# A change to a kernel

A Trainium2 kernel in raw Bass. Each change is traced through the code before it is run; then its result is given, and at the end why.

## The inputs

From the reference program:

~~~python
D_MODEL = 1024
BATCH = 1
SEQ = 512
DEPTH = 2
DEC_BATCH = 8
DEC_SEQ = 1
PAST_LEN = 2048
PAGE_SIZE = 128
N_EVEN = (DEPTH + 1) // 2
N_ODD = DEPTH // 2
HG_HEADS = 4
HG_DK = 128
HG_DV = 128
HG_CHUNK = 64
MLA_HEADS = 4
Q_LORA = 384
KV_LORA = 256
NOPE_DIM = 128
ROPE_DIM = 64
V_DIM = 128
ROPE_THETA = 10000.0
MLA_SCALE = (NOPE_DIM + ROPE_DIM) ** -0.5
Q_BLOCK = 128
CONV_DIM = D_MODEL
CONV_WIDTH = 31
PEER_HEADS = 8
N_KEYS = 128
N_EXPERTS = N_KEYS * N_KEYS
PEER_DK = 256
PEER_HALF = PEER_DK // 2
PEER_TOPK = 16
PEER_BLOCK = 256
DN_ALPHA = (2 * DEPTH) ** 0.25
DN_BETA = (8 * DEPTH) ** -0.25
LN_EPS = 1e-5
RMS_EPS = 1e-6
HG_QK_W = HG_HEADS * HG_DK
HG_V_W = HG_HEADS * HG_DV
MIX_IN_SIZES = (HG_QK_W, HG_QK_W, HG_V_W, HG_V_W, Q_LORA, KV_LORA, ROPE_DIM)
MIX_IN = sum(MIX_IN_SIZES)
SPLIT_POINTS = [int(v) for v in np.cumsum(MIX_IN_SIZES)[:-1]]
MIX_OUT = HG_V_W + MLA_HEADS * V_DIM
kernel_name = 'hybrid_hgrn2_mla_conformer_peer_step'
~~~

## The kernel

This version passes the check below. Parts that the changes do not touch are left out, as marked.

~~~python
from contextlib import ExitStack
import concourse.bass as bass
import numpy as np
from concourse import mybir
F32 = mybir.dt.float32
F32R = mybir.dt.float32r
U32 = mybir.dt.uint32
I32 = mybir.dt.int32
ALU = mybir.AluOpType
ACT = mybir.ActivationFunctionType
AX = mybir.AxisListType
P = 128
D = 1024
KC = D // P
TP, TS = 512, 8
T = TP + TS
# ... lines 17 to 22 left out
QL, KVL, ROPE = 384, 256, 64
# ... lines 24 to 28 left out
CW = 31
# ... lines 30 to 37 left out
SCALE = float(128 + ROPE) ** -0.5
# ... lines 39 to 47 left out
PT = TT // QT
BT = 8
FIND, PLAIN, BATCHES = 16, 4, TT // BT
# ... lines 51 to 60 left out
VEC = {}
_at = 0
for _name, _n in (("ln_g00", KC), ("ln_g01", KC), ("ln_g10", KC), ("ln_g11", KC),
                  ("ln_b00", KC), ("ln_b01", KC), ("ln_b10", KC), ("ln_b11", KC),
                  ("b_pw1", 2 * KC), ("b_dw", KC), ("cln_g", KC), ("cln_b", KC), ("b_pw2", KC),
                  ("q_norm", QC), ("kv_norm", CC), ("out_norm", 1), ("lb", 3 * H), ("w_dw", CW * KC)):
# ... lines 67 to 82 left out
        self.eng, self.sem, self.n = eng, sem, 0
# ... lines 84 to 98 left out
    def sb(self, name, shape, dt=F32, align=None):
        if align and self.nc.sbuf_base % align:
            self.sb(name + "_gap", [P, (align - self.nc.sbuf_base % align) // 4])
        return self.ctx.enter_context(self.nc.sbuf_tensor(f"{self.name}_{name}", shape, dt))
    def sem(self, name):
        self.sems.append(self.nc.alloc_semaphore(name=f"{self.name}_{name}"))
        return self.sems[-1]
# ... lines 106 to 118 left out
def load_constants(nc, a, k, arrive):
    with Stage(nc, "load") as s:
        zeroed = s.sem("zeroed")
        filled = s.sem("filled")
        with s.block() as block:
            @block.sync
            def _(sp):
                sp.dma_start(k.ring[:, 0], a["w_mix"][0]).then_inc(arrive.slab[0], 16)
                for c in range(KC):
                    sp.dma_start(k.x[:, c], a["x_t"][:, c]).then_inc(arrive.rows[c], 16)
                sp.dma_start(k.ring[:, 1], a["w_mix"][1]).then_inc(arrive.slab[1], 16)
                sp.dma_start(k.vec[:], a["vecs"]).then_inc(arrive.vec, 16)
            @block.vector
            def _(v):
                v.memset(k.mean_d[:], 1.0 / D)
                v.memset(k.ones[:], 1.0)
            @block.gpsimd
            def _(g):
                g.memset(k.ident[:], 0.0).then_inc(zeroed, 1)
                g.wait_ge(zeroed, 1)
                g.affine_select(out=k.ident[:], in_=k.ident[:], compare_op=ALU.not_equal, fill=1.0, base=0,
                                pattern=[[-1, P]], channel_multiplier=1).then_inc(filled, 1)
                g.iota(k.iota[:], pattern=[[1, P]], base=0, channel_multiplier=0,
                       allow_small_or_imprecise_dtypes=True).then_inc(filled, 1)
                g.wait_ge(filled, 2)
def linear(nc, k, name, w, rhs, out, m, kc, residual=False, bias=None, arrive=None):
    with Stage(nc, name) as s:
# ... lines 146 to 158 left out
        with s.block() as block:
            @block.sync
            def _(sp):
                for b in range(2):
                    sp.sem_inc(landed[b], 16)
                with sp.Fori(0, m // 2 - 1) as i:
                    for b in range(2):
                        wait(sp, slab_split, 2 * i + b + 1)
                        sp.dma_start(slab[:, b], w[bass.ds(2 * i + 2 + b, 1)].rearrange("o p k m -> (o p) k m")
                                     ).then_inc(landed[b], 16)
                if arrive:
                    sp.wait_ge(arrive.vec, 16)
            @block.tensor
            def _(pe):
                with pe.Fori(0, m // 2) as i:
                    for b in range(2):
                        pe.wait_ge(slab_split, 2 * i + b + 1)
                        pe.wait_ge(psum_free, 2 * i + b + 1)
                        for h in range(2):
                            o = k.ps[:, 2 * b + h, 0:TH]
                            for c in range(kc):
                                if b == 0 and h == 0:
                                    pe.wait_ge(rhs_split, c + 1)
                                pe.matmul(o, slab_l[:, b, c], rhs_h[:, c, h, 0:TH], start=(c == 0), stop=False)
                                pe.matmul(o, slab_h[:, b, c], rhs_l[:, c, h, 0:TH], start=False, stop=False)
                                mm = pe.matmul(o, slab_h[:, b, c], rhs_h[:, c, h, 0:TH], start=False, stop=(c == kc - 1))
                        mm.then_inc(summed, 1)
            @block.scalar
            def _(act):
                def high(i, b):
                    act.wait_ge(landed[b], 16 * i + 16)
                    act.activation(slab_h[:, b], slab[:, b], ACT.Copy).then_inc(slab_high, 1)
# ... lines 191 to 193 left out
                for c in range(kc):
                    if arrive:
                        act.wait_ge(arrive.rows[c], 16)
                    act.activation(rhs_h[:, c, :, 0:TH], halves(rhs[:, c]), ACT.Copy).then_inc(rhs_high, 1)
                if residual:
                    act.activation(out[:], k.x[:], ACT.Copy, scale=ALPHA).then_inc(scaled, 1)
# ... lines 200 to 207 left out
            def _(v):
# ... lines 209 to 212 left out
                def collect(i, b):
# ... lines 214 to 216 left out
                    if bias is not None:
                        at = VEC[bias] + 2 * i + b
                        ins = v.scalar_tensor_tensor(o, banks, k.vec[:, bass.ds(at, 1)], o, ALU.add, ALU.add)
# ... lines 220 to 224 left out
                v.sem_inc(psum_free, 2)
# ... lines 226 to 244 left out
def layer_norm(nc, k, name, r, g, b, out, func, ahead=(), store=None):
    with Stage(nc, name) as s:
# ... lines 247 to 262 left out
        with s.block() as block:
            if ahead:
                @block.sync
                def _(sp):
                    load_ahead(sp, ahead, fetched)
            elif store is not None:
                @block.sync
                def _(sp):
                    for h in range(2):
                        for c in range(0, KC, 4):
                            sp.wait_ge(out_ready, KC * h + c + 4)
                            sp.dma_start(store[:, c:c + 4, part[h]], out[:, c:c + 4, part[h]]).then_inc(stored, 16)
                    sp.wait_ge(stored, 16 * 4)
            @block.tensor
            def _(pe):
                for h in range(2):
                    for c in range(KC):
                        mm = pe.matmul(k.ps[:, h, 0:TH], k.mean_d[:], r[:, c, part[h]], start=(c == 0), stop=(c == KC - 1))
                    mm.then_inc(mean_ready, 1)
                for h in range(2):
                    for c in range(KC):
                        if c % 2 == 0:
                            pe.wait_ge(squared, KC // 2 * h + c // 2 + 1)
                        mm = pe.matmul(k.ps[:, 2 + h, 0:TH], k.mean_d[:], sq[:, c, part[h]],
                                       start=(c == 0), stop=(c == KC - 1))
                    mm.then_inc(var_ready, 1)
            @block.vector
            def _(v):
                chain = Chain(v, link)
                def centre(h):
                    v.wait_ge(mean_ready, h + 1)
                    for c in range(0, KC, 2):
                        rh = r[:, c:c + 2, part[h]]
                        v.tensor_tensor(rh, rh, bc(k.ps[:, h, 0:TH], 1, 2), ALU.subtract).then_inc(centred, 1)
                centre(0)
                centre(1)
                for h in range(2):
                    v.wait_ge(var_ready, h + 1)
                    v.tensor_scalar(var[:, part[h]], k.ps[:, 2 + h, 0:TH], LN_EPS, None, ALU.add).then_inc(var_copied, 1)
                    v.wait_ge(rooted, h + 1)
                    inverse_root(chain, var[:, part[h]], rstd[:, part[h]], newton[:, part[h]])
                    for c in range(0, KC, 2):
                        rh = r[:, c:c + 2, part[h]]
                        v.tensor_tensor(rh, rh, bc(rstd[:, part[h]], 1, 2), ALU.mult).then_inc(normed, 1)
            @block.scalar
            def _(act):
                def root(h):
                    act.wait_ge(var_copied, h + 1)
                    act.activation(rstd[:, part[h]], var[:, part[h]], ACT.Sqrt).then_inc(rooted, 1)
                def affine(h, c):
                    act.activation(out[:, c, part[h]], r[:, c, part[h]], func, bias=k.col(b, c), scale=k.col(g, c)
                                   ).then_inc(out_ready, 1)
                for h in range(2):
                    for c in range(0, KC, 2):
                        act.wait_ge(centred, KC // 2 * h + c // 2 + 1)
                        act.activation(sq[:, c:c + 2, part[h]], r[:, c:c + 2, part[h]], ACT.Square).then_inc(squared, 1)
                root(0)
                root(1)
                for h in range(2):
                    for c in range(KC):
                        act.wait_ge(normed, KC // 2 * h + c // 2 + 1)
                        affine(h, c)
class Kept:
    def __init__(self, nc, ctx):
        def sb(name, shape, dt=F32):
            return ctx.enter_context(nc.sbuf_tensor(name, shape, dt))
# ... lines 329 to 332 left out
        self.ident = sb("ident", [P, P])
        self.iota = sb("iota", [P, P])
        self.ring = sb("ring", [P, 2, KC, P])
        self.ps = ctx.enter_context(nc.psum_tensor("ps", [P, 8, 512], F32))
    def col(self, name, j=0):
        at = VEC[name] + j
        return self.vec[:, at:at + 1]
def recurrence(nc, k, a, proj, cat):
    ON_ACT = 5
    with Stage(nc, "rec") as s:
        kk = s.sb("k", [P, H, T])
        pre = s.sb("pre", [P, H, TP])
        fs = s.sb("fs", [P, H, TS])
        suf = s.sb("suf", [P, H, TP])
        kd = s.sb("kd", [P, 2, H, TP])
        qd = s.sb("qd", [P, 2, H, TP])
# ... lines 349 to 365 left out
        cleared = s.sem("cleared")
# ... lines 367 to 385 left out
        with s.block() as block:
            @block.sync
            def _(sp):
                sp.dma_start(masks[:], a["masks"]).then_inc(landed, 16)
                for n in range(TS):
                    sp.dma_start(one[:, n], a["state_hgrn"][n]).then_inc(one_landed, 16)
                for n in range(TS):
                    sp.wait_ge(new_ready, n + 1)
                    sp.dma_start(a["new_hgrn_s"][n], one[:, n]).then_inc(stored, 16)
                    if n == TS // 2:
                        sp.wait_ge(state_ready, NCH)
                        sp.dma_start(a["new_hgrn_p"], states[:, NCH - 1]).then_inc(stored, 16)
                sp.wait_ge(stored, 16 * TS + 16)
            @block.gpsimd
            def _(pool):
                pool.memset(attn[:], 0.0).then_inc(cleared, 1)
                pool.memset(suf[:], 1.0).then_inc(cleared, 1)
                pool.memset(kd[:, 0], 0.0).then_inc(cleared, 1)
                pool.memset(qd[:, 0], 0.0).then_inc(cleared, 1)
                pool.memset(kd[:, 1], 0.0).then_inc(cleared, 1)
            @block.scalar
            def _(act):
                act.wait_ge(lb_m, 1)
                act.activation(lb[:, 0:3], lb[:, 0:3], ACT.Exp).then_inc(lb_e, 1)
                act.activation(pre[:], proj[:, H:2 * H, 0:TP], ACT.Sigmoid)
                act.activation(fs[:], proj[:, H:2 * H, TP:T], ACT.Sigmoid).then_inc(sig, 1)
                act.activation(kk[:], proj[:, H:2 * H], ACT.Sigmoid, scale=-1.0).then_inc(sig, 1)
                for n in range(0, TS, 2):
                    act.wait_ge(v_spread, n + 2)
                    act.activation(spread[:, n:n + 2].rearrange("p n h d -> p n (h d)"), k.ps[:, n:n + 2, :], ACT.Copy
# ... lines 416 to 419 left out
                for n in range(TS):
                    for h in range(H):
                        ins = act.activation(one[:, n, h], one[:, n, h], ACT.Copy, scale=fs[:, h, n:n + 1])
                    ins.then_inc(scaled, 1)
                act.wait_ge(level_read, ON_ACT)
                for level in range(ON_ACT, LEVELS):
# ... lines 426 to 428 left out
                    for b in range(0, CL, 2 * m):
                        rows, cols = slice(b, b + m), slice(b + m, b + 2 * m)
                        new = k.ps[rows, bank:bank + 4, :].rearrange("s h (c t) -> s (h c) t", t=CL)
                        ins = act.activation(attn[rows].rearrange("s h c t -> s (h c) t")[:, :, cols], new[:, :, cols], ACT.Copy)
                    ins.then_inc(act_read, 1)
                act.wait_ge(turned, 2)
                act.activation(kt[:, 2:4].rearrange("s h c d -> s h (c d)"), k.ps[:, 2:4, :], ACT.Copy).then_inc(kt_act, 1)
                for c in range(NCH):
                    act.wait_ge(chunk_ready, c + 1)
                    act.activation(cat[:, 0:H, c * CL:(c + 1) * CL], k.ps[:, 4 + c, :].rearrange("p (h t) -> p h t", h=H), ACT.Copy)
            @block.vector
            def _(v):
# ... lines 441 to 474 left out
                for level in range(1, LEVELS + 1):
                    m = 1 << (level - 1)
                    if level == 2:
                        v.wait_ge(cleared, 5)
# ... lines 479 to 491 left out
                    kdv, kkv, sv, qdv, qv, pv = (z.rearrange("p h (n b) -> p h n b", b=block_of) for z in (
                        kd[:, level % 2], kk[:, :, 0:TP], suf[:], qd[:, level % 2], q[:, :, 0:TP], pre[:]))
# ... lines 494 to 496 left out
                    if level == 1:
                        v.wait_ge(cleared, 1)
# ... lines 499 to 501 left out
                def sample(n):
                    v.wait_ge(spread_read, TS // 2)
                    v.wait_ge(scaled, n + 1)
                    for h in range(H):
                        ins = v.scalar_tensor_tensor(one[:, n, h], spread[:, n, h], kk[:, h, TP + n:TP + n + 1], one[:, n, h],
# ... lines 507 to 528 left out
                v.tensor_copy(cat[:, 0:H, TP:T], k.ps[:, 0, 0:TS * H].rearrange("p (n h) -> p h n", h=H))
            @block.tensor
            def _(pe):
                for h in range(H):
                    mm = pe.transpose(k.ps[0:TS, 0, h * P:(h + 1) * P], proj[:, MIX - H + h, TP:T], k.ident[:])
                mm.then_inc(v_turned, 1)
                for c in range(NCH):
                    for h in range(H):
                        mm = pe.transpose(k.ps[:, 4 + c, h * P:(h + 1) * P], proj[:, MIX - H + h, c * CL:(c + 1) * CL], k.ident[:])
                mm.then_inc(v_turned, 1)
                for n in range(TS):
# ... lines 540 to 543 left out
                    pe.matmul(k.ps[:, n, :], k.ident[0:TS, n:n + 1].broadcast_to([TS, P]), vs[:], start=True, stop=True
# ... lines 545 to 562 left out
                for h in range(H):
                    for c in range(NCH):
                        t = slice(c * CL, (c + 1) * CL)
                        mm = pe.transpose(k.ps[:, h, t], kd[:, 0, h, t], k.ident[:])
# ... lines 567 to 575 left out
                def read_state(n):
                    pe.wait_ge(new_ready, n + 1)
                    for h in range(H):
                        mm = pe.matmul(k.ps[:, 0, n * H + h:n * H + h + 1], one[:, n, h], q[:, h, TP + n:TP + n + 1],
# ... lines 580 to 597 left out
def norms(nc, k, proj, cat, ckv, rstd, ahead):
# ... lines 599 to 601 left out
    with Stage(nc, "norms") as s:
# ... lines 603 to 615 left out
        with s.block() as block:
            @block.sync
            def _(sp):
                load_ahead(sp, ahead, fetched)
            @block.scalar
            def _(act):
                act.activation(sq[:, 0:H], cat[:, 0:H], ACT.Square).then_inc(squared, 1)
                act.activation(sq[:, H:], proj[:, CQ:CQ + QC + CC], ACT.Square).then_inc(squared, 1)
                act.wait_ge(copied, 1)
                act.activation(rstd[:], var[:], ACT.Sqrt).then_inc(rooted, 1)
            @block.tensor
            def _(pe):
                pe.wait_ge(masked, 1)
                pe.wait_ge(squared, 1)
                for h in range(2):
                    for j, n in enumerate(norm_of):
                        if h == 0 and j == H:
                            pe.wait_ge(squared, 2)
                        mm = pe.matmul(k.ps[:, h, 0:TH], mean[:, n], sq[:, j, h * TH:(h + 1) * TH],
                                       start=(j == 0), stop=(j == len(norm_of) - 1))
                mm.then_inc(summed, 1)
                pe.wait_ge(inverse, 1)
                for n in range(H, len(sizes)):
                    for h in range(2):
                        mm = pe.matmul(k.ps[:, 2 * (n % 4) + h, 0:TH], k.ident[:, GP * n:GP * n + 1].broadcast_to([P, P]),
                                       rstd[:, h * TH:(h + 1) * TH], start=True, stop=True)
                    mm.then_inc(spread, 1)
            @block.vector
            def _(v):
                chain = Chain(v, link)
                chain(v.memset(mean[:], 0.0))
                for n, size in enumerate(sizes):
# ... lines 648 to 656 left out
                v.sem_inc(inverse, 1)
                for n in range(H, len(sizes)):
# ... lines 659 to 664 left out
                    for o, x, g, c in pairs:
                        v.scalar_tensor_tensor(halves(o), halves(x), k.col(g, c), root, ALU.mult, ALU.mult)
def latent_queries(nc, k, a, proj, wuq, wuk, qn, qabs, qpe, qodd, kpe, ckv, pages, ct, landed):
    with Stage(nc, "lq") as s:
# ... lines 669 to 682 left out
        with s.block() as block:
            @block.sync
            def _(sp):
                for half in range(2):
                    p = slice(ROPE * half, ROPE * half + ROPE)
                    sp.dma_start(cos[p], a["cos"]).then_inc(tables, 16)
                    sp.dma_start(sin[p], a["sin"]).then_inc(tables, 16)
                    sp.dma_start(plain[p], proj[0:ROPE, 3 * H + QC + CC, :]).then_inc(tables, 16)
                    sp.dma_start(swapped[p], proj[ROPE:P, 3 * H + QC + CC, :]).then_inc(tables, 16)
                sp.dma_start(a["new_lat"], ckv[:]).then_inc(stored, 16)
                fetch_pages(sp, a, pages, ct[0], 0, landed[0], 0)
                fetch_pages(sp, a, pages, ct[1], 1, landed[1], 0)
                sp.wait_ge(k_ready, 1)
                sp.dma_start(a["new_kpe"], kpe[0:ROPE]).then_inc(stored, 16)
                sp.wait_ge(turned, H // 2)
                sp.dma_start(qodd[:], qpe[ROPE:P, :, TP:T]).then_inc(stored, 16)
                sp.wait_ge(stored, 48)
            @block.gpsimd
            def _(pool):
                for n in range(2):
                    fetch_pages(pool, a, pages, ct[n], n, landed[2 + n], 1)
            @block.tensor
            def _(pe):
# ... lines 706 to 715 left out
                for pair in range(H // 2):
                    for sw in range(2):
                        pe.wait_ge(free, n - 1)
                        at = H * P + sw * H * ROPE + pair * P
                        for b in range(2):
                            for c in range(QC):
                                mm = pe.matmul(k.ps[:, 2 * (n % 2) + b, 0:TH], wuq[:, c, at:at + P],
# ... lines 723 to 736 left out
            def _(act):
                for m in range(H * CC):
                    act.wait_ge(abs_ready, m + 1)
                    act.copy(halves(qabs[:, m // CC, m % CC]), k.ps[:, 4 + 2 * (m % 2):6 + 2 * (m % 2), 0:TH]
                             ).then_inc(abs_free, 1)
            @block.vector
            def _(v):
# ... lines 744 to 752 left out
                for pair in range(H // 2):
                    v.wait_ge(ready, H + 2 * pair + 1)
                    v.tensor_tensor(halves(qpe[:, pair]), k.ps[:, 0:2, 0:TH], halves(cos[:]), ALU.mult).then_inc(free, 1)
                    v.wait_ge(ready, H + 2 * pair + 2)
                    v.tensor_tensor(halves(swapped[:]), k.ps[:, 2:4, 0:TH], halves(sin[:]), ALU.mult).then_inc(free, 1)
                    v.wait_ge(free, H + 2 * pair + 2)
                    v.tensor_tensor(qpe[:, pair], qpe[:, pair], swapped[:], ALU.add).then_inc(turned, 1)
                    v.wait_ge(turned, pair + 1)
# ... lines 761 to 768 left out
def attention(nc, k, a, qabs, qpe, qodd, kpe, ckv, proj, pages, ct, landed):
# ... lines 770 to 773 left out
    prob = [[row(2 * H + 2 * b + i)[:, 0:TP] for i in range(2)] for b in range(2)]
    pt = [row(3 * H + i)[:, 0:TP] for i in range(2)]
    sprob, spt = row(3 * H + 2)[:, 0:TP], row(3 * H + 3)[:, 0:TP]
# ... lines 777 to 785 left out
    with Stage(nc, "pa") as s:
# ... lines 787 to 805 left out
        add = s.sb("add", [P, CC, TS, H])
# ... lines 807 to 837 left out
        S, PT, R, SC, TR, O = 0, 1, 2, 3, 5, 7
        with s.block() as block:
            @block.gpsimd
            def _(pool):
                pool.memset(mask[:], 0.0).then_inc(zeroed, 1)
                pool.wait_ge(zeroed, 1)
                pool.affine_select(out=mask[:], in_=mask[:], compare_op=ALU.is_ge, fill=-1.0e30, base=0,
                                   pattern=[[-1, P]], channel_multiplier=1).then_inc(masked, 1)
                for n in range(2, TS):
                    pool.wait_ge(weighed, n - 1)
                    fetch_pages(pool, a, pages, ct[n % 2], n, landed[2 + n % 2], 1)
            @block.sync
            def _(sp):
                for n in range(2, TS):
                    sp.wait_ge(weighed, n - 1)
                    fetch_pages(sp, a, pages, ct[n % 2], n, landed[n % 2], 0)
            @block.tensor
            def _(pe):
                def prompt_scores(n):
                    for i, (qb, h) in enumerate(items[n]):
# ... lines 858 to 864 left out
                        mm = pe.matmul(o[:, qb * P:w], k.ident[:], mask[:], start=False, stop=True)
# ... lines 866 to 878 left out
                def turn_prompt(n):
# ... lines 880 to 882 left out
                    for i, (qb, h) in enumerate(items[n]):
                        for kb in range(qb + 1):
                            mm = pe.transpose(k.ps[:, TR + i, kb * P:(kb + 1) * P], prob[n % 2][i][:, kb * P:(kb + 1) * P], k.ident[:])
                    mm.then_inc(p_turned, 1)
                def turn_sample(n):
# ... lines 888 to 890 left out
                    for j in range(GN):
                        mm = pe.transpose(k.ps[:, PT, j * P:(j + 1) * P], sprob[:, j * P:(j + 1) * P], k.ident[:])
                    mm.then_inc(sp_turned, 1)
                def prompt_out(n):
# ... lines 895 to 897 left out
                    for i, (qb, h) in enumerate(items[n]):
                        for c in range(CC):
                            at = i * KVL + c * P
                            for kb in range(qb + 1):
                                mm = pe.matmul(k.ps[:, O, at:at + P], ctok[:, kb, c * P:(c + 1) * P],
# ... lines 903 to 916 left out
                for c in range(CC):
                    for t in range(NCH):
                        mm = pe.transpose(k.ps[:, TR + c, t * P:(t + 1) * P], ckv[:, c, t * P:(t + 1) * P], k.ident[:])
# ... lines 920 to 937 left out
                pe.transpose(k.ps[0:TS, S, 0:P], smx[:], k.ident[:])
                pe.transpose(k.ps[0:TS, S, P:2 * P], stot[:], k.ident[:]).then_inc(mx_turned, 1)
                pe.wait_ge(w_ready, 1)
                pe.transpose(k.ps[:, PT, 0:TS], wpad[:].rearrange("n g x -> n (g x)"), k.ident[0:TS, 0:TS])
# ... lines 942 to 951 left out
            def _(v):
                chain = Chain(v, link)
                def prompt_max(n):
# ... lines 955 to 957 left out
                    for i, (qb, h) in enumerate(items[n]):
# ... lines 959 to 961 left out
                def prompt_probs(n):
                    v.wait_ge(exped, n + 1)
                    chain(v.reciprocal(total[:, n % 2], total[:, n % 2]))
                    for i, (qb, h) in enumerate(items[n]):
# ... lines 966 to 972 left out
                def take_turned(n):
# ... lines 974 to 976 left out
                    for i, (qb, h) in enumerate(items[n]):
# ... lines 978 to 980 left out
                def take_out(n):
                    v.wait_ge(o_ready, n + 1)
                    for i, (qb, h) in enumerate(items[n]):
# ... lines 984 to 990 left out
                for c in range(CC):
                    v.tensor_copy(qa[:, c, :, 0:H].rearrange("p n h -> p h n"), qabs[:, :, c, TP:T])
                by_head = qa[0:ROPE, CC, :, 0:H].rearrange("p n (a b) -> p b a n", b=2)
                v.tensor_copy(by_head[:, 0], qpe[0:ROPE, :, TP:T])
                v.tensor_copy(by_head[:, 1], qodd[:]).then_inc(q_ready, 1)
                v.wait_ge(q_ready, 1)
                for c in range(CC):
                    v.tensor_tensor(prod[:, c], qa[:, c, :, 0:H], bc(ckv[:, c, TP:T], 2, H), ALU.mult)
                v.tensor_tensor(prod[0:ROPE, CC], qa[0:ROPE, CC, :, 0:H], bc(kpe[0:ROPE, TP:T], 2, H), ALU.mult).then_inc(prod_ready, 1)
# ... lines 1000 to 1006 left out
                chain(v.tensor_tensor(pick8[:], snew[0:TS].rearrange("m n h -> m h n"), bc(k.ident[0:TS, 0:TS], 1, H), ALU.mult))
                v.tensor_reduce(new8[:], pick8[:], AX.X, ALU.add)
                v.tensor_reduce(sel[:], k.ident[:].rearrange("p (g x) -> p g x", g=NGR)[:, :, 0:H].rearrange("p g h -> p h g"),
# ... lines 1010 to 1035 left out
                v.tensor_tensor(dg8[:], bc(m8[:], 1, TS), bc(k.ident[0:TS, 0:TS], 2, H), ALU.mult).then_inc(w_ready, 1)
                v.wait_ge(w_turned, 1)
                v.tensor_tensor(wrow[:], bc(k.ps[:, PT, 0:TS], 2, H), bc(sel[:], 1, TS), ALU.mult).then_inc(wrow_ready, 1)
                for c in range(CC):
                    ins = v.tensor_tensor(add[:, c], bc(ckv[:, c, TP:T], 2, H),
# ... lines 1041 to 1043 left out
                for c in range(CC):
                    v.tensor_tensor(olat[:, :, c, TP:T].rearrange("p h n -> p n h"), add[:, c],
                                    k.ps[:, SC + c, 0:NS].rearrange("p (n h) -> p n h", n=TS), ALU.add)
            @block.scalar
            def _(act):
                def prompt_exp(n):
# ... lines 1050 to 1052 left out
                    for i, (qb, h) in enumerate(items[n]):
                        w = (qb + 1) * P
                        ins = act.activation(prob[n % 2][i][:, 0:w], k.ps[:, SC + i, 0:w], ACT.Exp, bias=mx[:, n % 2, i:i + 1],
                                             scale=SCALE, accum_out=total[:, n % 2, i:i + 1])
                    ins.then_inc(exped, 1)
                prompt_exp(0)
                for n in range(TS):
# ... lines 1060 to 1062 left out
                    act.activation(sprob, k.ps[:, S, :], ACT.Exp, bias=nmx[:, n:n + 1], scale=SCALE,
# ... lines 1064 to 1067 left out
                    act.activation(spt, k.ps[:, PT, :], ACT.Copy).then_inc(spt_ready, 1)
# ... lines 1069 to 1071 left out
                act.activation(w8[:].rearrange("n g h -> n (g h)"), w8[:].rearrange("n g h -> n (g h)"), ACT.Exp, scale=SCALE
                               ).then_inc(w_exped, 1)
def latent_values(nc, k, a, olat, rstd, cat):
    with Stage(nc, "lv") as s:
# ... lines 1076 to 1081 left out
        with s.block() as block:
            @block.sync
            def _(sp):
                sp.dma_start(w[:], a["w_uv"]).then_inc(landed, 16)
                load_ahead(sp, slabs(k, a["w_mix_out"]), fetched)
            @block.tensor
            def _(pe):
                for n in range(H):
                    for b in range(2):
                        mm = pe.matmul(k.ps[:, 2 * n + b, 0:TH], k.ident[:, GP * n:GP * n + 1].broadcast_to([P, P]),
                                       rstd[:, b * TH:(b + 1) * TH], start=True, stop=True)
                    mm.then_inc(spread, 1)
                pe.wait_ge(landed, 16)
                for h in range(H):
                    pe.wait_ge(used, h + 1)
                    for b in range(2):
                        for c in range(CC):
                            mm = pe.matmul(k.ps[:, 2 * h + b, 0:TH], w[:, h, c], olat[:, h, c, b * TH:(b + 1) * TH],
                                           start=(c == 0), stop=(c == CC - 1))
                    mm.then_inc(ready, 1)
            @block.vector
            def _(v):
                for n in range(H):
                    v.wait_ge(spread, n + 1)
                    v.scalar_tensor_tensor(halves(cat[:, n]), halves(cat[:, n]), k.col("out_norm", 0),
                                           k.ps[:, 2 * n:2 * n + 2, 0:TH], ALU.mult, ALU.mult).then_inc(used, 1)
            @block.scalar
            def _(act):
                for h in range(H):
                    act.wait_ge(ready, h + 1)
                    act.copy(halves(cat[:, H + h]), k.ps[:, 2 * h:2 * h + 2, 0:TH])
# ... lines 1113 to 1138 left out
class Overlay:
    def __init__(self, nc, s, name, size):
        self.nc, self.name = nc, f"{s.name}_{name}"
        self.at = (nc.sbuf_base + 63) // 64 * 64
        self.end = self.at + size
# ... lines 1144 to 1146 left out
class Row:
    def __init__(self, over):
        self.over, self.at = over, over.at
    def sb(self, name, shape, dt=F32):
        n = 4
        for d in shape[1:]:
            n *= d
        t = self.over.nc.alloc_sbuf_tensor_at(f"{self.over.name}_{name}", shape, dt, offset=self.at)
        self.at += (n + 31) // 32 * 32
        assert self.at <= self.over.end, (name, self.at - self.over.end)
        return t
def peer_layer(nc, k, a, layer):
    with Stage(nc, f"peer{layer}") as s:
# ... lines 1160 to 1163 left out
        layer_norm(nc, k, f"ln{layer}1", r, f"ln_g{layer}1", f"ln_b{layer}1", k.x, ACT.Identity,
                   slabs(k, (a["w_pw1"][KC], a["w_pw1"][0])) if layer == 0 else (), a["y"] if layer else None)
def peer_experts(nc, k, a, layer, xh, r):
    with Stage(nc, f"experts{layer}") as s:
# ... lines 1168 to 1205 left out
        gated = then.sb("gated", [P, TP])
        ah = then.sb("ah", [P, 2, TP], F32R)
        al = then.sb("al", [P, 2, TP], F32R)
# ... lines 1209 to 1275 left out
        with s.block() as block:
            @block.sync
            def _(sp):
# ... lines 1279 to 1309 left out
                for b in range(2):
                    sp.sem_inc(slab_landed[b], 16)
# ... lines 1312 to 1424 left out
            def _(pe):
# ... lines 1426 to 1453 left out
                def turn_picks(n):
                    pe.wait_ge(ijg_ready, n + 1)
                    for c in range(3):
                        mm = pe.transpose(turn[:, c], ijg[:, c], k.ident[:])
# ... lines 1458 to 1466 left out
                pe.sem_inc(g_ready, 4)
# ... lines 1468 to 1522 left out
                for c in range(KC):
                    mm = pe.transpose(y_turn[:, c // 4, c % 4, 0:TG], acc[0:TG, c * P:(c + 1) * P], k.ident[0:TG, 0:TG])
                mm.then_inc(y_turned, 1)
            @block.scalar
            def _(act_e):
                def slab_top(s, b):
# ... lines 1529 to 1531 left out
                    act_e.activation(slab_h[:, b % 2], slab[:, b % 2], ACT.Copy).then_inc(slab_high, 1)
                def high(n, b, behind_gelu=False):
# ... lines 1534 to 1536 left out
                    act_e.activation(uh[:, b % 4], u[:, b % 2], ACT.Copy).then_inc(high_done, 1)
# ... lines 1538 to 1541 left out
                def copy_q(s, b):
                    act_e.wait_ge(summed, s + 1)
                    act_e.wait_ge(score_ready, s + 1)
                    act_e.activation(halves(q[:, b % 2, 0:T]), q_of, ACT.Copy).then_inc(q_copied, 1)
                def copy_gates(n, b, v):
                    for m in range(2):
                        act_e.wait_ge(g_ready, 2 * n + m + 5)
                        at = BT * (b % PT) + 4 * m
                        act_e.activation(g[:, v % 2, :, at:at + 4], k.ps[:, 4 + m, :].rearrange("j (t i) -> j i t", t=4), ACT.Copy
                                         ).then_inc(g_free, 1)
                act_e.sem_inc(q_copied, 1)
                act_e.sem_inc(score_ready, 2)
                act_e.sem_inc(gelu_ready, 2)
                act_e.sem_inc(g_free, 2)
                for b in range(4):
                    act_e.sem_inc(hid_stored[b], 16)
                for b in range(2):
                    act_e.sem_inc(g_stored[b], 64)
                slab_top(0, 0)
                for c in range(KC):
                    act_e.activation(xh[:, c, :, 0:TH], halves(k.x[:, c]), ACT.Copy).then_inc(x_high, 1)
# ... lines 1563 to 1617 left out
            def _(v):
# ... lines 1619 to 1626 left out
                v.sem_inc(score_free, 1)
# ... lines 1628 to 1739 left out
                v.tensor_tensor(number[:], k.ident[:], k.iota[:], ALU.mult).then_inc(idx_made, 1)
# ... lines 1741 to 1752 left out
                def one_hot(n, at, b):
                    tok = slice(at, at + BT)
# ... lines 1755 to 1761 left out
                def tile(t, last=False):
                    chain = Chain(v, elink)
                    first = ONES + PER_TILE * t
                    for b in range(PLAIN + LAST if last else PER_TILE):
# ... lines 1766 to 1771 left out
                        at = b - PLAIN + 1
                        if 0 <= at < BATCHES:
                            one_hot(BATCHES * t + at, BT * at, at)
# ... lines 1775 to 1819 left out
                def pair(i):
                    for par in range(2):
                        for b in range(GB):
                            m = 2 * GB * i + GB * par + b
                            split(m, b)
                            if not isinstance(m, int) or 0 < m < NK + 1 - LOW:
                                low(NK + m + LOW - 1, b + LOW - 1)
                            if not isinstance(m, int) or m >= LAG:
                                add_pick(m - LAG, (GB * par + b - LAG) % 16)
                            if not isinstance(m, int) or m + 1 < NK:
                                product(m + 1, (b + 1) % GB, (GB * par + b + 1) // GB % 2)
                product(0, 0, 0)
                pair(0)
                with v.Fori(1, NG // 2 - 1) as i:
                    pair(i)
                pair(NG // 2 - 1)
                for n in range(P - LAG, P):
                    add_pick(n, n % 16)
                for n, c in enumerate(chunks):
                    v.wait_ge(chunk_done, n + 1)
                    v.scalar_tensor_tensor(r[:, c, 0:TD], k.x[:, c, 0:TD], ALPHA, k.ps[:, c, 0:TD], ALU.mult, ALU.add
                                           ).then_inc(bank_read, 1)
                v.wait_ge(y_turned, 1)
                for b in range(2):
                    cs = slice(4 * b, 4 * b + 4)
# ... lines 1845 to 1853 stand in the diff
        slab_h = t.sb("slab_h", [P, 2, KC, P], F32R)
        slab_l = t.sb("slab_l", [P, 2, KC, P], F32R)
        rhs_h = t.sb("rhs_h", [P, KC, 2, TW], F32R, align=64)
        rhs_l = t.sb("rhs_l", [P, KC, 2, TW], F32R, align=64)
        gate = t.sb("gate", [P, 2, T])
        ext = t.sb("ext", [P, KC, LEFT + T])
        exts = t.sb("exts", [P, KC, TS, CW])
        old = t.sb("old", [P, KC, TS, LEFT])
# ... lines 1862 to 1867 stand in the diff
        rhs_split = t.sem("rhs_split")
        slab_high = t.sem("slab_high")
        slab_split = t.sem("slab_split")
        summed = t.sem("summed")
# ... lines 1872 to 1878 stand in the diff
        diag_ready = t.sem("diag_ready")
        diag_used = t.sem("diag_used")
        def banks(c, b):
            at = 4 * (c % 2) + 2 * b
            return k.ps[:, at:at + 2, 0:TH]
        with t.block() as block:
            @block.sync
            def _(sp):
                for c in range(1, KC):
                    for b in range(2):
                        sp.wait_ge(slab_split, 2 * c + b - 1)
                        sp.dma_start(slab[:, b], w[c + KC * (b == GATE)]).then_inc(landed[b], 16)
                    if c == 2:
                        sp.dma_start(old[:], a["state_conv"]).then_inc(old_landed, 16)
                sp.wait_ge(glu, KC)
                sp.dma_start(a["new_conv_p"], ext[:, :, TP:TP + LEFT]).then_inc(stored, 16)
# ... lines 1895 to 1900 stand in the diff
                    for b in range(2):
                        pe.wait_ge(slab_split, 2 * c + b + 1)
                        if c >= 2:
                            if b == GATE:
                                pe.wait_ge(sig, c - 1)
                            else:
                                pe.wait_ge(glu, c - 1)
                        for h in range(2):
                            o = banks(c, b)[:, h]
                            for n in range(KC):
                                if c == 0 and b == 0 and h == 0:
                                    pe.wait_ge(rhs_split, n + 1)
                                pe.matmul(o, slab_l[:, b, n], rhs_h[:, n, h, 0:TH], start=(n == 0), stop=False)
                                pe.matmul(o, slab_h[:, b, n], rhs_l[:, n, h, 0:TH], start=False, stop=False)
                                mm = pe.matmul(o, slab_h[:, b, n], rhs_h[:, n, h, 0:TH], start=False, stop=(n == KC - 1))
                        mm.then_inc(summed, 1)
                pe.wait_ge(glu, KC)
# ... lines 1918 to 1924 stand in the diff
                def high(c, b):
                    if c:
                        act.wait_ge(landed[b], 16 * c)
                        act.wait_ge(summed, 2 * c + b - 1)
                    act.activation(slab_h[:, b], slab[:, b], ACT.Copy).then_inc(slab_high, 1)
                def diagonals(j):
# ... lines 1931 to 1942 stand in the diff
                    else:
                        act.wait_ge(summed, 2 * c + 1)
# ... lines 1945 to 1957 stand in the diff
                def low(c, b):
                    v.wait_ge(slab_high, 2 * c + b + 1)
                    v.tensor_tensor(slab_l[:, b], slab[:, b], slab_h[:, b].bitcast(F32), ALU.subtract).then_inc(slab_split, 1)
                def gated(c):
                    v.wait_ge(summed, 2 * c + 2)
                    v.wait_ge(sig, c + 1)
                    v.scalar_tensor_tensor(halves(ext[:, c, LEFT:LEFT + T]), banks(c, VALUE), k.col("b_pw1", c), halves(gate[:, c % 2]),
                                           ALU.add, ALU.mult).then_inc(glu, 1)
                def tap(c, j):
                    o = y[:, c, 0:TP]
                    v.wait_ge(glu, c + 1)
                    if j == 0:
                        v.wait_ge(cleared, 1)
                        v.tensor_scalar(o, ext[:, c, 0:TP], k.col("w_dw", c * CW), k.col("b_dw", c), ALU.mult, ALU.add
                                        ).then_inc(done[c], 1)
                    else:
                        v.wait_ge(done[c], j)
                        v.scalar_tensor_tensor(o, ext[:, c, j:j + TP], k.col("w_dw", c * CW + j), o, ALU.mult, ALU.add
                                               ).then_inc(done[c], 1)
                def samples():
                    v.wait_ge(old_landed, 16)
                    v.wait_ge(glu, KC)
                    v.tensor_copy(exts[:, :, :, LEFT], ext[:, :, LEFT + TP:LEFT + T])
                    chain(v.tensor_copy(exts[:, :, :, 0:LEFT], old[:]))
                    v.tensor_copy(tails[:], exts[:, :, :, 1:CW]).then_inc(tails_ready, 1)
                    for c in range(KC):
                        ws = k.vec[:, VEC["w_dw"] + c * CW:VEC["w_dw"] + (c + 1) * CW]
                        ins = v.tensor_tensor(prod[:, c], exts[:, c], bc(ws, 1, TS), ALU.mult)
                    chain(ins)
                    chain(v.tensor_reduce(y[:, :, TP:T], prod[:], AX.X, ALU.add))
                    v.tensor_tensor(y[:, :, TP:T], y[:, :, TP:T], bc(k.vec[:, VEC["b_dw"]:VEC["b_dw"] + KC], 2, TS), ALU.add)
                low(0, 0)
                for n in range(KC):
                    v.wait_ge(rhs_high, n + 1)
                    v.tensor_tensor(rhs_l[:, n, :, 0:TH], halves(k.x[:, n]), rhs_h[:, n, :, 0:TH].bitcast(F32), ALU.subtract
# ... lines 1993 to 2004 stand in the diff
                    if c + 1 < KC:
                        low(c + 1, VALUE)
                    gated(c)
                    for n in range(at, at + share):
                        tap(*taps[n])
                    at += share
                samples()
                for n in range(at, len(taps)):
                    tap(*taps[n])
def conv_module(nc, k, a, r):
    with Stage(nc, "conv") as s:
        y = s.sb("y", [P, KC, T])
        pointwise_conv(nc, k, a, y)
        act_in = s.sb("act", [P, KC, T])
        layer_norm(nc, k, "cln", y, "cln_g", "cln_b", act_in, ACT.Silu, slabs(k, a["w_pw2"]))
        linear(nc, k, "pw2", a["w_pw2"], act_in, r, KC, KC, residual=True, bias="b_pw2")
def build(nc, a):
    with ExitStack() as ctx:
        k = Kept(nc, ctx)
        for layer in range(2):
            with Stage(nc, f"layer{layer}") as s:
                wide = s.sb("wide", [P, MIX, T])
                r = wide[:, 0:KC]
                if layer == 0:
                    arrive = Arrivals(s)
# ... lines 2030 to 2033 left out
                layer_norm(nc, k, f"ln{layer}0", r, f"ln_g{layer}0", f"ln_b{layer}0", k.x, ACT.Identity,
                           slabs(k, a["peer_wq"][layer]))
            peer_layer(nc, k, a, layer)
_OUTS = {"y": (P, KC, T), "new_lat": (P, CC, T), "new_kpe": (ROPE, T), "new_hgrn_p": (P, H, P),
         "new_hgrn_s": (TS, P, H, P), "new_conv_p": (P, KC, CW - 1), "new_conv_s": (P, KC, TS, CW - 1)}
# ... lines 2039 to 2044 left out
def _layout(i):
    swap = np.r_[ROPE // 2:ROPE, 0:ROPE // 2]
    x = np.concatenate([i["x_prompt"].reshape(TP, D), i["x_sample"].reshape(TS, D)])
# ... lines 2048 to 2056 left out
    pos = np.r_[0:TP, [PAST] * TS].astype(np.float32)
# ... lines 2058 to 2067 left out
    vec += [cols(i["conv_b_pw1"][0]), cols(i["conv_b_dw"][0]), cols(i["conv_ln_g"][0]), cols(i["conv_ln_b"][0]),
            cols(i["conv_b_pw2"][0]), cols(i["mla_q_norm"][0]), cols(i["mla_kv_norm"][0]), cols(i["hg_out_norm"][0]),
            cols(i["hg_lb_logits"]), i["conv_w_dw"][0].reshape(CW, KC, P).transpose(2, 1, 0).reshape(P, -1)]
    return {
# ... lines 2072 to 2084 left out
        "state_conv": i["state_conv"][0].reshape(TS, CW - 1, KC, P).transpose(3, 2, 0, 1),
# ... lines 2086 to 2092 left out
def kernel(**inputs):
# ... lines 2094 to 2105 left out
    prompt = [z[:TP] for z in tok]
    sample = [z[TP:].reshape(TS, 1, -1) for z in tok]
    out = (prompt[0][None], sample[0], prompt[1][None, None], prompt[2][None, None],
           o["new_hgrn_p"].transpose(1, 0, 2)[None, None],
           o["new_conv_p"].transpose(2, 1, 0).reshape(1, 1, CW - 1, D),
           sample[1][None], sample[2][None], o["new_hgrn_s"].transpose(0, 2, 1, 3)[None],
           o["new_conv_s"].transpose(2, 3, 1, 0).reshape(1, TS, CW - 1, D))
    return tuple(np.ascontiguousarray(z) for z in out)
~~~

## The check

Each version is built for the chip and then run in the instruction-level simulator with its race detector on. The run must end, and the outputs must be finite and agree with the reference within bounds. A version can fail by a data race, a semaphore race, a deadlock, NaN or inf, wrong values, a read of memory that it has not written, or a refusal by the build. The simulator fills memory that was never written with NaN and refuses most reads of bytes that still belong to an earlier tile.

## Change 1, to the kernel above

~~~diff
--- before.py
+++ after.py
@@ -1845,9 +1845,12 @@
                     v.scalar_tensor_tensor(r[:, cs, TD:T], k.x[:, cs, TD:T], ALPHA, y_turn[:, b, :, 0:TG], ALU.mult, ALU.add)
 def pointwise_conv(nc, k, a, y):
     LEFT = CW - 1
-    ON_DVE = 5
-    ON_PE = KC - ON_DVE
+    ON_POOL, ON_DVE = 2, 4
+    ON_PE = KC - ON_POOL - ON_DVE
+    PE_FIRST = KC - ON_PE
     GATE, VALUE = 0, 1
+    MADE = 4
+    lent = [(c, j) for j in range(CW) for c in range(ON_POOL)]
     with Stage(nc, "convin") as t:
         w = a["w_pw1"]
         slab = k.ring
@@ -1862,6 +1865,7 @@
         tails = t.sb("tails", [P, KC, TS, LEFT])
         prod = t.sb("prod", [P, KC, TS, CW])
         diag = t.sb("diag", [P, 2, ON_PE, P])
+        term = t.sb("term", [P, MADE, TP])
         landed = [t.sem(f"landed{b}") for b in range(2)]
         old_landed = t.sem("old_landed")
         rhs_high = t.sem("rhs_high")
@@ -1872,7 +1876,9 @@
         sig = t.sem("sig")
         cleared = t.sem("cleared")
         glu = t.sem("glu")
-        done = [t.sem(f"done{c}") for c in range(ON_DVE)]
+        done = [t.sem(f"done{c}") for c in range(ON_POOL + ON_DVE)]
+        begun = t.sem("begun")
+        term_ready = t.sem("term_ready")
         tails_ready = t.sem("tails_ready")
         link = t.sem("link")
         stored = t.sem("stored")
@@ -1895,6 +1901,15 @@
                 sp.wait_ge(tails_ready, 1)
                 sp.dma_start(a["new_conv_s"], tails[:]).then_inc(stored, 16)
                 sp.wait_ge(stored, 32)
+            @block.gpsimd
+            def _(pool):
+                pool.wait_ge(begun, ON_POOL)
+                for n, (c, j) in enumerate(lent[ON_POOL:]):
+                    o = y[:, c, 0:TP]
+                    pool.wait_ge(term_ready, n + 1)
+                    if j > 1:
+                        pool.wait_ge(done[c], j - 1)
+                    pool.tensor_tensor(o, o, term[:, n % MADE], ALU.add).then_inc(done[c], 1)
             @block.tensor
             def _(pe):
                 for c in range(KC):
@@ -1918,7 +1933,7 @@
                 for j in range(CW):
                     for n in range(ON_PE):
                         pe.wait_ge(diag_ready, ON_PE * j + n + 1)
-                        pe.matmul(k.ps[:, n, :], diag[:, j % 2, n], ext[:, ON_DVE + n, j:j + TP], start=(j == 0), stop=(j == CW - 1)
+                        pe.matmul(k.ps[:, n, :], diag[:, j % 2, n], ext[:, PE_FIRST + n, j:j + TP], start=(j == 0), stop=(j == CW - 1)
                                   ).then_inc(diag_used, 1)
             @block.scalar
             def _(act):
@@ -1931,12 +1946,27 @@
                     for n in range(ON_PE):
                         if j > 1:
                             act.wait_ge(diag_used, ON_PE * (j - 2) + n + 1)
-                        act.activation(diag[:, j % 2, n], k.ident[:], ACT.Copy, scale=k.col("w_dw", (ON_DVE + n) * CW + j)
+                        act.activation(diag[:, j % 2, n], k.ident[:], ACT.Copy, scale=k.col("w_dw", (PE_FIRST + n) * CW + j)
                                        ).then_inc(diag_ready, 1)
+                def lend(n):
+                    c, j = lent[n]
+                    act.wait_ge(glu, c + 1)
+                    if j == 0:
+                        act.activation(y[:, c, 0:TP], ext[:, c, 0:TP], ACT.Identity, bias=k.col("b_dw", c),
+                                       scale=k.col("w_dw", c * CW)).then_inc(begun, 1)
+                    else:
+                        m = n - ON_POOL
+                        if m >= MADE:
+                            before, tap_of = lent[n - MADE]
+                            act.wait_ge(done[before], tap_of)
+                        act.activation(term[:, m % MADE], ext[:, c, j:j + TP], ACT.Copy, scale=k.col("w_dw", c * CW + j)
+                                       ).then_inc(term_ready, 1)
                 high(0, 0)
                 for n in range(KC):
                     act.activation(rhs_h[:, n, :, 0:TH], halves(k.x[:, n]), ACT.Copy).then_inc(rhs_high, 1)
                 high(0, 1)
+                at = 0
+                act.wait_ge(cleared, 1)
                 for c in range(KC):
                     if c + 1 < KC:
                         high(c + 1, GATE)
@@ -1945,13 +1975,23 @@
                     if c >= 2:
                         act.wait_ge(glu, c - 1)
                     act.activation(halves(gate[:, c % 2]), banks(c, GATE), ACT.Sigmoid, bias=k.col("b_pw1", KC + c)).then_inc(sig, 1)
+                    share = 0 if c < 2 else 4
+                    for n in range(at, at + share):
+                        lend(n)
+                    at += share
                     if c + 1 < KC:
                         high(c + 1, VALUE)
+                    for n in range(at, at + share):
+                        lend(n)
+                    at += share
                 for j in range(CW):
                     diagonals(j)
+                    if at < len(lent):
+                        lend(at)
+                        at += 1
                 act.wait_ge(diag_used, ON_PE * CW)
                 for n in range(ON_PE):
-                    act.activation(y[:, ON_DVE + n, 0:TP], k.ps[:, n, :], ACT.Identity, bias=k.col("b_dw", ON_DVE + n))
+                    act.activation(y[:, PE_FIRST + n, 0:TP], k.ps[:, n, :], ACT.Identity, bias=k.col("b_dw", PE_FIRST + n))
             @block.vector
             def _(v):
                 chain = Chain(v, link)
@@ -1993,12 +2033,12 @@
                                     ).then_inc(rhs_split, 1)
                 low(0, 1)
                 v.memset(ext[:, :, 0:LEFT], 0.0).then_inc(cleared, 1)
-                taps = [(c, j) for pair in ((0, 1), (2, 3), (4,)) for j in range(CW) for c in pair]
+                taps = [(c, j) for pair in ((2, 3), (4, 5)) for j in range(CW) for c in pair]
                 at = 0
                 for c in range(KC):
                     if c + 1 < KC:
                         low(c + 1, GATE)
-                    share = 0 if c < 2 else 5
+                    share = 0 if c < 4 else 6
                     for n in range(at, at + share):
                         tap(*taps[n])
                     at += share
~~~

### Trace

1. The diff, hunk by hunk.
 - Constants: `ON_POOL, ON_DVE = 2, 4`, so `ON_PE = 2` and `PE_FIRST = 6`; `MADE = 4`; `lent` holds 62 pairs (0,0),(1,0),(0,1),(1,1)...(1,30).
 - Space: `term` [P,4,512] is added, and `diag` shrinks through ON_PE from 3 to 2.
 - Semaphores: `done` has six entries; `begun` and `term_ready` are new.
 - Pool: a new block adds `term` slots into `y[:, c, 0:TP]`.
 - PE: its moving operand becomes `ext[:, PE_FIRST + n, ...]`, in banks 0 and 1.
 - ACT: `lend`, a wait on `cleared`, lends between the slab copies and between diagonals, and PE_FIRST in the drain.
 - DVE: taps on channels 2..5, share 6 from c = 4.

2. Channel cover. Pool with ACT takes 0,1; DVE takes 2,3,4,5; PE takes 6,7. Each has 31 taps and one bias: `b_dw` enters through ACT Identity at j = 0, through the DVE `tensor_scalar` at j = 0, or in the ACT drain. The weight columns are `c * CW + j`, and (6+n)*31+j for PE. Every element of `y[:, :, 0:TP]` is written.

3. Lend counts. For c = 2..7 the ACT loop lends 4 + 4, i.e. 48 entries. The diagonal loop has 31 trips and lends the other 14, so `at` reaches 62. The Pool loop has 60 items and waits `term_ready` up to 60; ACT increments it for n = 2..61, which is 60 times.

4. Term slots: can ACT overwrite a term that Pool still reads? For n = 6, m = 4, slot 0: `lent[2]` is (0,1), so `act.wait_ge(done[0], 1)`. Pool item 0 is (0,1), reads slot 0 and gives `done[0]` its first increment. For n = 35, m = 33, slot 1: `lent[31]` = (1,15), Pool item 29, also slot 1, the 15th increment of `done[1]`. The last, n = 61: `lent[57]` = (1,28), item 55, slot 3, as is m = 59. The wait names exactly the previous reader.

5. Pool read-modify-write. Item 0 waits `begun` 2, so both ACT Identity writes of y have finished. Item 2, (0,2), waits `done[0]` 1; the last, (1,30), waits `done[1]` 29. The Trainium skill warns, on the GPSIMD page, that consecutive Pool instructions are no barrier between cores; here every dependent add waits on its predecessor's increment, so that does not bite. Visibility of the term is ordered by `pool.wait_ge(term_ready, n + 1)`.

6. Could a wait be met by the wrong increment? `done[0]` and `done[1]` are raised by Pool alone, one per tap, each behind the previous one's value. `done[2..5]` are raised by DVE alone. `begun` and `term_ready` have ACT as the only source, and ScalarE is strict FIFO by the TensorE page. No clear is printed inside the block.

7. ACT reads of `ext`. `lend` waits `glu` c+1, that is 1 or 2, which covers columns LEFT onward. Columns 0:LEFT are covered by `act.wait_ge(cleared, 1)`. Could that new wait hang? The DVE memset comes after `low(0, 0)`, the eight rhs subtractions and `low(0, 1)`; these need `slab_high` 2 and `rhs_high` 8, all issued by ACT before the wait. It is met.

8. PE reads of columns 0:LEFT. PE waits `glu` 8 before these reads. Taps formerly started at c = 2 with a `cleared` wait; now they start at c = 4. At c = 4 DVE runs `tap(2, 0)`, which waits `cleared` before `gated(5)`, `gated(6)` and `gated(7)`. So `glu` 8 still implies the memset finished. Moving the share later than c = 7 would have lost this; c = 4 keeps it.

9. DVE taps. At c = 4 the first six are (2,0),(3,0)...(3,2); `glu` 4 is already past. Through c = 7, 24 taps reach j = 11 of pair (2,3); the other 100 run after `samples()`. Each j > 0 waits `done[c]` j. The j = 0 wait for `glu` 5 or 6 in pair (4,5) is met after the loop.

10. Cross-engine cycle? At c = 2 ACT issues `high(3, GATE)`, the sigmoid, then lends n = 0..3, waiting `glu` 2. That needs `gated(1)`, which follows `low(2, VALUE)`, fed by ACT's `high(2, VALUE)` at c = 1; `gated(1)` needs `sig` 2, also past. From then on a lend waits only on Pool, and Pool only on earlier ACT instructions. `high(3, VALUE)` sits behind four lends, none waiting on DVE beyond `glu` 2. At c = 7 and in the diagonal loop the same holds, so PE's `diag_ready` always arrives.

11. Diagonals. `diag[:, j % 2, n]` reuse waits `diag_used` 2(j-2)+n+1; at j = 2, n = 0 that is 1, the matmul of j = 0. The last is 2*28+2 = 58 at j = 30. The drain waits 62 = 2*31. Banks 0 and 1 held gate sums of even c; `glu` 8 follows `sig` 8, so ACT has read them. PE keeps each accumulation in its own bank with start at j = 0.

12. y between engines. DVE's `samples()` writes `y[:, :, TP:T]`, Pool and ACT write 0:TP of channels 0,1: different bytes. The next user of y is `layer_norm`, in another block. The last four Pool adds are not waited on by another engine inside this one; `Stage` and the block's end are left out. `layer_norm` likewise leaves its last ACT writes of `out` to that block end. That Pool completion is covered too is not shown in print and is the residual doubt.

13. Operands. Pool's `tensor_tensor` uses SBUF fp32 only, no PSUM. ACT Identity and Copy take [P,1] `k.col` scales as elsewhere; Copy carries no bias. Shapes are all [128,512].

14. Space. `term` adds 8192 bytes and `diag` loses 1024, net 7168. Estimate: kept about 27.9 KB (x 16640, ring 8192, vec 1512, squares), `wide` 45760 if MIX is 22, y 16640, slab splits 16384, rhs pair about 33.3 to 34.8 KB, gate 4160, ext 17600, exts and prod 15872, old and tails 15360, diag 2048, term 8192. That gives about 203 to 205 thousand bytes against about 208 KiB. MIX, TW and part of `Kept` are unprinted, so an exact total cannot be formed, but about 8 KB seems free.

15. Weighing. No ordering, count or cycle fault was found. The riskiest new access is ACT's rewrite of `term[:, m % MADE]` under Pool's read, closed by `act.wait_ge(done[before], tap_of)`. The remaining risks are the unprinted space figures and the block's end for Pool. A pass is forecast.

Verdict before the run: it passes the check (chance of passing: 86 in 100).

### Result

The version passed the check. It also gave the right result on a Trainium2 chip.

## Why change 1 passed

A near version failed with a data race:

~~~text
RaceCondition: Single-core race (core 0)
WRITE(convin_term) without proper synchronization with prior op READ(convin_term) which is Pool instruction #336, but this WRITE is only synchronized with Pool instructions through #335.
Prior Instruction I-14093 :  PL TensorTensor wait:S[convin_term_ready]>=1 out=[dt.float32@conv_y_set:[[4160, 128], [1, 512]]] in=[dt.float32@conv_y_set:[[4160, 128], [1, 512]], dt.float32@convin_term_set:[[2048, 128], [1, 512]]] op=AluOpType.add  update:S[convin_done0]++1
[cut]
~~~

From that version to this one:

~~~diff
--- before.py
+++ after.py
@@ -1880,5 +1880,4 @@
         begun = t.sem("begun")
         term_ready = t.sem("term_ready")
-        term_added = t.sem("term_added")
         tails_ready = t.sem("tails_ready")
         link = t.sem("link")
@@ -1912,5 +1911,4 @@
                         pool.wait_ge(done[c], j - 1)
                     pool.tensor_tensor(o, o, term[:, n % MADE], ALU.add).then_inc(done[c], 1)
-                    pool.sem_inc(term_added, 1)
             @block.tensor
             def _(pe):
@@ -1960,5 +1958,6 @@
                         m = n - ON_POOL
                         if m >= MADE:
-                            act.wait_ge(term_added, m - MADE + 1)
+                            before, tap_of = lent[n - MADE]
+                            act.wait_ge(done[before], tap_of)
                         act.activation(term[:, m % MADE], ext[:, c, j:j + TP], ACT.Copy, scale=k.col("w_dw", c * CW + j)
                                        ).then_inc(term_ready, 1)
~~~

The easiest place to break is ACT's reuse of a `term` slot while Pool may still read it. Write m = 4 (n = 6) goes to slot 0, which Pool's add for (0, 1) reads. The line `act.wait_ge(done[before], tap_of)` takes `lent[2]` = (0, 1), so it waits for `done[0]` to reach 1. That increment is attached to the reading add itself by `.then_inc(done[c], 1)`. Pool raises `done[0]` and `done[1]` once per tap and in tap order, so each value names one reader.

The near version waited on `term_added`, raised by a separate `pool.sem_inc(term_added, 1)` behind the add. The message says that the WRITE of `convin_term` is synchronized with Pool only through #335, while the READ is #336. That READ is I-14093, which waits `convin_term_ready` >= 1 and updates `convin_done0`: the add of item 0. The WRITE is likely m = 4, since the message does not print it.

The deciding rule comes from the Trainium skill's PSUM page: an increment on a sequencer instruction can fire once prior instructions are dispatched, while an engine-attached update fires on completion. The message agrees, counting the standalone increment as no proof of #336. The near version's add already carried the `done[c]` increment; only ACT's wait ignored it.

The trace in hindsight. The forecast was right. Step 4 decided it: it matched each slot rewrite to the increment of the add that last read the slot. It did not say that this increment counts because it rides on the add.

Step 9 is false: "24 taps reach j = 11 of pair (2,3); the other 100 run after". The share of 6 is run twice per c, before and after `gated(c)`, so c = 4..7 issues 48 taps, reaching j = 23, and 76 of 124 remain. The ordering there is unaffected.

Step 8 is also wrong to say that a share later than c = 7 "would have lost this". The new `act.wait_ge(cleared, 1)` stands before every sigmoid, and each `gated(c)` waits for `sig` c+1, so `glu` 8 implies the finished memset wherever the taps start.

Step 14 rested on unprinted sizes and step 12 on the unprinted block end. The pass settles that the build found space and that the checker saw no race on the last four adds.

To carry over. When a buffer slot is handed back from Pool to another engine, check that the writer waits on an increment that shows the reading instruction complete, such as one attached to that instruction, and not on a separate `sem_inc` behind it with no wait for that instruction and no drain between; then match slot, item and value for the first and last reuse.
